# A change to a kernel

A Trainium2 kernel in raw Bass. Each change is traced through the code before it is run; then its result is given, and at the end why.

## The inputs

From the reference program:

~~~python
D_MODEL = 1024
BATCH = 1
SEQ = 256
DEPTH = 1
SSM_WIDTH = D_MODEL
SSM_GROUP = 16
SSM_GROUPS = SSM_WIDTH // SSM_GROUP
SSM_STATE = 64
SSM_CHUNK = 128
DT_MIN = 1e-3
DT_MAX = 1e-1
HEAD_DIM = 64
HEADS_PER_GROUP = D_MODEL // 128
DILATED_GROUPS = ((128, 1), (512, 4), (2048, 16))
N_DIL = len(DILATED_GROUPS)
ATTN_WIDTH = HEADS_PER_GROUP * HEAD_DIM
QKV_WIDTH = N_DIL * ATTN_WIDTH
ROPE_DIM = HEAD_DIM // 4
ROPE_THETA = 500000.0
Q_BLOCK = 128
NEG_INF = -1e30
EPS = 1e-6
SPLITS = (SSM_WIDTH, SSM_WIDTH, QKV_WIDTH, QKV_WIDTH, QKV_WIDTH, ATTN_WIDTH, D_MODEL, D_MODEL)
IN_WIDTH = sum(SPLITS)
HG_HEADS = 4
HG_DK = 128
HG_DV = 128
HG_WIDTH = HG_HEADS * HG_DK
HG_CHUNK = 64
DA_HEADS = 4
DA_HEAD = 64
DA_VDIM = 2 * DA_HEAD
DA_QK_WIDTH = DA_HEADS * 2 * DA_HEAD
DA_WIDTH = DA_HEADS * DA_VDIM
ROPE_THETA_2 = 10000.0
N_GROUPS = 4
EXPERTS_PER_GROUP = 8
N_EXPERTS = N_GROUPS * EXPERTS_PER_GROUP
TOP_K = 2
D_FF_EXPERT = 512
MOE_BLOCK = 128
def setup_inputs(seed=0):
    out = dict(first_inputs(seed))
    for name, value in second_inputs(seed + 1).items():
        if name != "x":
            out[name + "_2"] = value
    return out
def setup_inputs(seed=0):
    import zlib
    import numpy as np
    out = dict(_drawn_inputs(seed))
    spreads = {}
    factors = {'norm_w': 3.113,
     'lam_re': 200.0,
     'lam_im': 2.731,
     'b_re': 2.885,
     'b_im': 4.164,
     'c_im': 2.961,
     'q_norm_w': 3.795,
     'k_norm_w': 4.434,
     'hg_out_norm_2': 28.88,
     'da_k_norm_2': 15.481,
     'da_out_norm_2': 107.351,
     'b_router_group_2': 29.112,
     'b_router_expert_2': 31.856,
     'norm_mix_2': 2.956,
     'da_q_norm_2': 4.734,
     'norm_moe_2': 7.776}
    for name, (base, spread) in spreads.items():
        noise = np.random.default_rng([zlib.crc32(name.encode()), seed]).standard_normal(out[name].shape)
        drawn = base * np.exp(spread * noise) if base else spread * noise
        out[name] = __import__('jax').numpy.asarray(drawn.astype(out[name].dtype))
    for name, factor in factors.items():
        out[name] = (out[name] * factor).astype(out[name].dtype)
    return out
~~~

## The kernel

This version passes the check below. Parts that the changes do not touch are left out, as marked.

~~~python
import math
from contextlib import ExitStack
import numpy as np
import concourse.bass as bass
from concourse import mybir
F32 = mybir.dt.float32
I32 = mybir.dt.int32
ALU = mybir.AluOpType
ACT = mybir.ActivationFunctionType
AX = mybir.AxisListType
P = 128
T = 256
# ... lines 13 to 25 left out
ATT_TOKENS = np.arange(T).reshape(P, 2).T
CONST_AT = {}
# ... lines 28 to 34 left out
def constants():
    c = np.zeros((P, NCONST), np.float32)
# ... lines 37 to 39 left out
    p = np.arange(P)[:, None]
    put("ident", np.eye(P))
    for i in range(2):
        t, s = ATT_TOKENS[i][:, None], ATT_TOKENS.reshape(1, T)
        own = ATT_TOKENS[i][None, :]
        rows = [(s <= t) & (t - s <= 128), (own <= t) & ((t - own) % 4 == 0), (own <= t) & ((t - own) % 16 == 0)]
        put(f"mask{i}", np.concatenate([np.where(r, 0.0, NEG) for r in rows], 1))
    put("none", 0.0)
    put("causal", np.where(np.arange(P)[None, :] <= p, 0.0, NEG))
    put("tri64", (p % 64) <= np.arange(64)[None, :])
    put("slots", np.arange(1, 33) - PLACE0)
    put("upper", (p <= np.arange(P)[None, :]) - PLACE0 * np.eye(P))
    put("iota", np.arange(16)[None, :])
    put("chunk0", (np.arange(256) % 64 != 0)[None, :])
    put("inv_freq", (np.float32(500000.0) ** (-np.arange(0, 16, 2, dtype=np.float32) / np.float32(16)))[None, :])
    inv = np.float32(10000.0) ** (-np.arange(32, dtype=np.float32) / np.float32(32))
    ang = (p + P * np.arange(2)[None, :]).astype(np.float32)[:, :, None] * inv[None, None, :]
    put("cos2", np.cos(ang.astype(np.float32)).reshape(P, 64))
    put("sin2", np.sin(ang.astype(np.float32)).reshape(P, 64))
    put("halfpi", HALF_PI)
    put("eps", EPS)
    put("folds", np.array([-0.25, -0.5, -HALF_PI])[None, :])
    put("ones", 1.0)
    for n in (4, 8):
        put(f"lower{n}", -2.0 ** -126 * np.tri(n, n, -1).reshape(1, n * n))
# ... lines 65 to 97 left out
NSEM_RING = 8
UNIT = 4096
# ... lines 100 to 112 left out
def ssm_layout(inputs):
    par = np.empty((P, 3, 32), np.float32)
    for n, name in enumerate(("lam_re", "lam_im")):
        par[:, n] = inputs[name][0].reshape(32, 2, 64).transpose(1, 2, 0).reshape(P, 32)
    par[:, 2] = np.broadcast_to(inputs["log_dt"][0].reshape(32, 2, 1), (32, 2, 64)).transpose(1, 2, 0).reshape(P, 32)
    bt = np.zeros((2, 4, 2, 16, 8, 2, 64), np.float32)
    ct = np.zeros((2, 2, 64, 8, 4, 2, 16), np.float32)
    for n, part in enumerate(("re", "im")):
        b = inputs["b_" + part][0].reshape(8, 4, 2, 64, 16)
        c = inputs["c_" + part][0].reshape(8, 4, 2, 16, 64)
# ... lines 123 to 125 left out
    return par.reshape(P, 96), bt.reshape(2, P, 1024), ct.reshape(2, P, 1024)
def qk_columns(inputs):
    gains = np.concatenate([inputs["q_norm_w"][0], inputs["k_norm_w"][0]])
    gains = np.concatenate([np.ones((6, 16), np.float32), gains[:, 16:]], 1)
    return np.concatenate([gains, gains], 1).T
def qk_rows(inputs):
    gains = np.concatenate([inputs["q_norm_w"][0], inputs["k_norm_w"][0]])[:, :16]
    return np.broadcast_to(gains.reshape(1, 96), (P, 96))
def column_layout(inputs):
    return np.concatenate([inputs[name][0].reshape(KD, P).T for name in ("norm_w", "d_skip")], 1)
LAID_OUT = ("positions", "q_norm_w", "k_norm_w", "lam_re", "lam_im", "log_dt", "b_re", "b_im", "c_re", "c_im", "norm_w", "d_skip", "norm_mix_2")
FRONT = ([(f"u{n}", "w_in", W1COLS["u"] + 512 * n, 8) for n in range(2)]
# ... lines 138 to 148 left out
IN_UNITS = ("w_in", "w_glu", "w_ssm_out", "w_attn_out", "w_o", "w_in_2", "w_branch_hg_2", "w_branch_da_2", "w_out_2",
            "w1_2", "w3_2", "w2_2")
def front_units(inputs):
    units = np.empty((len(FRONT), P, UNIT), np.float32)
    for n, (_, name, c0, k) in enumerate(FRONT):
        w = inputs[name][0]
        w = w if c0 is None else w[:, c0:c0 + 512]
        if name == "w_in" and c0 < 1024:
            units[n] = w.reshape(k, P, 4, P).transpose(1, 2, 0, 3).reshape(P, UNIT)
        else:
            units[n] = w.reshape(k, P, -1).transpose(1, 0, 2).reshape(P, UNIT)
    return units
def wo_units(inputs):
    return inputs["w_o"][0].reshape(KD, P, 2, 512).transpose(2, 1, 0, 3).reshape(2, P, UNIT)
def expert_units(inputs):
    units = np.empty((8, 12, P, 4, 2, 512), np.float32)
    for m, name in enumerate(("w1_2", "w3_2")):
        w = inputs[name][0].reshape(8, 4, 4, 2, P, 512).transpose(0, 2, 4, 1, 3, 5)
        for half in range(2):
            units[:, 4 * half + 2 * m:4 * half + 2 * m + 2] = w[:, 2 * half:2 * half + 2]
# ... lines 169 to 175 stand in the diff
    with stack:
        def sb(name, shape, dt=F32):
            return stack.enter_context(nc.sbuf_tensor(name, shape, dt))
        def sem(name):
            return stack.enter_context(nc.semaphore(name))
        mem = sb("mem", [P, 6 * UNIT + 22528])
        ring = mem[:, 0:NSEM_RING * UNIT].rearrange("p (s n) -> p s n", s=NSEM_RING)
        area = mem[:, 6 * UNIT:]
        xres = sb("xres", [P, TT, D])
        xn = sb("xn", [P, TT, D])
        hT = sb("hT", [P, KD, T])
        con = sb("con", [P, NCONST])
        small = sb("small", [P, 972])
        psum = stack.enter_context(nc.psum_tensor("psum", [P, 8, 512], F32))
        banks = [psum[:, i, :] for i in range(8)]
        def C(name):
            a, w = CONST_AT[name]
            return con[:, a:a + w]
        ident = C("ident")
        halfpi, eps = C("halfpi"), C("eps")
        quarter_off, half_off, halfpi_off = (C("folds")[:, n:n + 1] for n in range(3))
        def carve(start, sizes):
            got, at = [], start
            for n in sizes:
                got.append(area[:, at:at + n])
                at += n
            assert at <= 22528, at
# ... lines 203 to 205 left out
        order = {u[0]: i for i, u in enumerate(FRONT)}
# ... lines 207 to 210 left out
        def load_unit(sp, n):
# ... lines 212 to 214 left out
            sp.dma_start(ring[:, s, :], A["front"][n]).then_inc(slot_loaded[s], 16)
        def unit_ready(pe, name):
# ... lines 217 to 219 left out
            return ring[:, n % SLOTS_BLOCKS, :].rearrange("p (k n) -> p k n", k=k)
        def project(pe, w, i, dst, lhs, c0=0):
# ... lines 222 to 225 left out
        def project_part(pe, w, i, dst, lhs, ks, c0=0):
            for k in ks:
                ins = pe.matmul(dst, lhs[:, k, P * i:P * i + P], w[:, k, c0:c0 + 512], start=(k == 0), stop=(k == lhs.shape[1] - 1))
            return ins
        def project_att(pe, w, i, dst):
            tokens = hT[:, :, :].rearrange("p k (j r) -> p k r j", r=2)
            for k in range(KD):
                ins = pe.matmul(dst, tokens[:, k, i], w[:, k, :], start=(k == 0), stop=(k == KD - 1))
            return ins
        def project_turned(pe, w, blocks, dst, rhs):
            nk = rhs.shape[1]
            for m in blocks:
                at = T * (m % 2)
                for k in range(nk):
                    ins = pe.matmul(dst[:, at:at + T], w[:, k, P * m:P * m + P], rhs[:, k, :], start=(k == 0), stop=(k == nk - 1))
            return ins
        def project_t(pe, w, m, dst, rhs):
            nk = rhs.shape[1]
            for k in range(nk):
# ... lines 245 to 250 stand in the diff
        FF = 512
        earlier_loads = [len(range(s, n_blocks, SLOTS_BLOCKS)) for s in range(SLOTS_BLOCKS)] + [0] * (NSEM_RING - SLOTS_BLOCKS)
        earlier_loads[4] += 1
        assert 2 * UNITS % NSEM_RING == 0
        AHEAD = UNITS
        IN_RING = {0: 4, 1: 5, 2: 6, 3: 7, 4: 3, 6: 0, 7: 1, 8: 2}
        QUADS = UNITS // 4
        first_loaded = sem("first_loaded")
        PAIR_SLOTS, QUAD_SLOTS = (4, 5, 6, 7, 3, 0), (4, 6, 3)
        pair_loaded, quad_loaded, right_loaded = [slot_loaded[s] for s in PAIR_SLOTS], [slot_loaded[s] for s in QUAD_SLOTS], slot_loaded[1]
        loads_ahead = [n + 1 for n in earlier_loads]
        sixth_sides = [hT[:, :, :].rearrange("p k t -> p (k t)"), area[:, 10240:12288]]
        eleventh, twelfth = area[:, 13312:17408], area[:, 18432:22528]
        sums_ = xn[:, :, :].rearrange("p i n -> p (i n)")
        tenth_parts = [area[:, 12288:13312], con[:, CONST_AT["mask0"][0]:CONST_AT["mask0"][0] + 1024], sums_[:, 0:1024], sums_[:, 1024:2048]]
        sixth_loaded, tenth_loaded, eleventh_loaded, twelfth_loaded = (sem(n) for n in (
            "sixth_loaded", "tenth_loaded", "eleventh_loaded", "twelfth_loaded"))
        def ring_slot(u):
            return u % NSEM_RING
        def load_double(sp, j, group, half):
            s = ring_slot(half * UNITS + 2 * j)
            at = 2 * UNIT * (j % 2)
            sp.dma_start(mem[:, UNIT * s:UNIT * s + 2 * UNIT], A["experts"][group, j // 2, :, at:at + 2 * UNIT]).then_inc(pair_loaded[j], 16)
        def load_quad(sp, j, group, half):
            s = ring_slot(half * UNITS + 4 * j)
            src = A["experts"][bass.ds(group, 1), j].rearrange("g p n -> p (g n)")
            sp.dma_start(mem[:, UNIT * s:UNIT * s + 4 * UNIT], src).then_inc(quad_loaded[j], 16)
        def load_last_two(sp, wait):
            s, last = (ring_slot(UNITS + m) for m in (10, 11))
            src = A["experts"][N_GROUPS - 1, QUADS - 1, :, 2 * UNIT:4 * UNIT]
            wait(10)
# ... lines 282 to 288 stand in the diff
            u = {there: unit for unit, there in IN_RING.items()}[slot]
            sp.dma_start(ring[:, slot, c], ahead_of(u, c)).then_inc(slot_loaded[slot], 16)
        def load_tenth(sp, q):
            sp.dma_start(tenth_parts[q], ahead_of(9, slice(1024 * q, 1024 * q + 1024))).then_inc(tenth_loaded, 16)
        def load_sixth(sp, side):
            sp.dma_start(sixth_sides[side], ahead_of(5, slice(2048 * side, 2048 * side + 2048))).then_inc(sixth_loaded, 16)
        work = mem[:, 4 * UNIT:6 * UNIT]
        phase = work[:, 0:1024].rearrange("p (b n) -> p b n", b=2)
        sin_t = work[:, 1024:2048].rearrange("p (b n) -> p b n", b=2)
        cos_t = work[:, 2048:3072].rearrange("p (b n) -> p b n", b=2)
        tmp_a, tmp_b = work[:, 3584:4096], work[:, 4096:4608]
        rot_re, rot_im = work[:, 4608:5120], work[:, 5120:5632]
        scanned = work[:, 5632:7680].rearrange("p (b a n) -> p b a n", b=2, a=2)
        scan_re, scan_im = scanned[:, :, 0, :], scanned[:, :, 1, :]
        pool_tmp = work[:, 7680:8192]
        uT_, BTr_, BTi_, CTr_, CTi_, fa_, fb_, Hr_, Hi_, ptmp2, qT_, kT_, v_ = carve(
            0, [2048, 1024, 1024, 1024, 1024, 512, 512, 1024, 1024, 512, 3072, 3072, 3072])
        uT = uT_.rearrange("p (j t) -> p j t", j=8)
        BTr, BTi = (b.rearrange("p (j s) -> p j s", j=8) for b in (BTr_, BTi_))
        CTr, CTi = (b.rearrange("p (j s) -> p j s", j=8) for b in (CTr_, CTi_))
# ... lines 309 to 404 left out
        ths_, tha_ = ring[:, 3, 0:2048], ring[:, 3, 2048:4096]
# ... lines 406 to 431 left out
        def first_piece(at, width):
            return A["first"][P * at:P * (at + width)].rearrange("(p n) -> p n", p=P)
        def sync_of_first_layer(sp):
            sp.dma_start(con[:, 0:NCONST1], first_piece(0, NCONST1)).then_inc(con_in, 16)
            for n in range(2):
                sp.dma_start(x_turned[:, 4 * n:4 * n + 4, :], first_piece(NCONST1 + 2048 * n, 1024)).then_inc(xT_in[n], 16)
                sp.dma_start(ring[:, 0, 1024 * n:1024 * n + 1024], first_piece(NCONST1 + 2048 * n + 1024, 1024)).then_inc(u_block_in[n], 16)
            sp.dma_start(ring[:, 0, 2048:4096], first_piece(NCONST1 + 4096, 2048)).then_inc(slot_loaded[0], 16)
            for n, dst in enumerate((BTr_, BTi_)):
# ... lines 441 to 452 left out
            def load(dst, src, **kw):
                sp.dma_start(dst, src, **kw).then_inc(par2_in, 16)
# ... lines 455 to 492 left out
        def scalar_of_first_layer(act):
# ... lines 494 to 508 left out
            def take_u(j):
                pj.to_read(act, PJ_U + j)
                pj.emptied(act.activation(uT[:, j, :], pj.tile(j)[:, 0:256], ACT.Copy), PJ_U + j)
            def folds(pr):
# ... lines 513 to 516 left out
                act.activation(decay[:, b, :, 1:256], bc(mag_c[:, 2 * pr:2 * pr + 2].unsqueeze(2), [P, 2, 255]), ACT.Copy)
# ... lines 518 to 552 left out
            for h in range(STEPS):
# ... lines 554 to 558 left out
                for d in dense_of(h):
# ... lines 560 to 569 left out
                    elif name[:-1] == "v":
# ... lines 571 to 573 left out
                    pj.emptied(act.activation(dst, pj.tile(s)[:, :], ACT.Copy), s)
# ... lines 575 to 584 left out
                    if s is not None and d == dense_of(h)[0]:
# ... lines 586 to 590 left out
                        tq.emptied(act.activation(dst[:, 2 * q:2 * q + 2, :].rearrange("p h t -> p (h t)"), tq.tile(s)[:, :], ACT.Copy,
                                                  scale=qk_col[:, w:w + 1]), s)
            gelu_tanh(1)
            for a in range(ATT_STEPS):
# ... lines 595 to 602 left out
                for w, s in enumerate(att_fills(a)):
                    tp.to_read(act, s)
                    tp.emptied(act.activation(pT[a % 2][:, w], tp.tile(s)[:, :], ACT.Copy), s)
# ... lines 606 to 629 left out
            pj.emptied(act.activation(first_product, pj.tile(PJ_WO)[:, :], ACT.Copy, scale=1.0 / 16), PJ_WO)
            for n, (s, i, c) in enumerate(((2, 0, 0), (4, 1, 1), (5, 0, 1), (6, 1, 0))):
# ... lines 632 to 634 left out
                if n == 2:
                    act.wait_ge(xT2_full, 1)
                    for k in range(4, 8):
                        act.activation(raw2[:, k, :], banks[4 + k // 2][:, 256 * (k % 2):256 * (k % 2) + 256], ACT.Copy,
# ... lines 639 to 642 left out
            act.activation(rows2, banks[2][:, 0:256], ACT.Copy).then_inc(rows2_ready, 1)
        def tensor_of_first_layer(pe):
# ... lines 645 to 652 left out
            def project_u(n, m):
# ... lines 654 to 657 left out
                w = ring[:, n, :].rearrange("p (m k n) -> p m k n", m=4, k=KD)
                s = PJ_U + 4 * n + m
                pj.to_fill(pe, s)
                for k in range(KD):
                    if s == 0:
                        pe.wait_ge(raw_ready, k + 1)
                    elif s == 2:
# ... lines 665 to 667 left out
            def inputs_of_two_pairs(j):
                if j >= 1:
                    pe.wait_ge(bu_free.sem, 2 * j)
                for n, BT in enumerate((BTr, BTi)):
# ... lines 672 to 675 left out
            def outputs_of_two_pairs(j):
# ... lines 677 to 681 left out
                for n, (CT, H) in enumerate(((CTr, Hr), (CTi, Hi))):
# ... lines 683 to 687 left out
            def scores(a):
                if a == 0:
                    pe.wait_ge(bu_free.sem, PAIRS)
                elif a >= 2:
                    pe.wait_ge(s_free.sem, a - 1)
                j, i = heads_and_tile(a)
                for g, at, keys in ((0, 0, slice(0, T)), (1, T, slice(P * i, P * i + P)), (2, T + P, slice(P * i, P * i + P))):
                    for w in range(2):
                        r = slice(64 * w, 64 * w + 64)
                        ins = pe.matmul(banks[4 + 2 * (a % 2) + w][:, at:at + keys.stop - keys.start],
# ... lines 698 to 739 left out
            def turn_p(a):
# ... lines 741 to 743 left out
                for w, s in enumerate(att_fills(a)):
# ... lines 745 to 748 left out
            def weigh_values(a):
# ... lines 750 to 754 left out
                for c, (tile, g) in enumerate(((0, 0), (1, 0), (i, 1), (i, 2))):
# ... lines 756 to 831 left out
        def vector_of_first_layer(dve):
# ... lines 833 to 898 left out
            def rope_angles():
# ... lines 900 to 906 left out
                c2 = float(np.float32(np.round((2 * math.pi - c1) * 2 ** 20) / 2 ** 20))
# ... lines 908 to 920 left out
            def rotate_and_scan(pr):
# ... lines 922 to 942 left out
                for part, (dst, src) in enumerate(((scan_re, rot_re), (scan_im, rot_im))):
                    if part:
                        dve.wait_ge(bu_free.sem, pr + 1)
                    ins = dve.tensor_tensor_scan(out=dst[:, b], data0=decay_[:, 512 * b:512 * b + 512], data1=src, initial=0.0,
# ... lines 947 to 1076 left out
            a11, a12, a21, a22 = (mT[:, k:k + 4, at:at + P] for at in (0, P) for k in (0, 4))
# ... lines 1078 to 1132 left out
        (PJ_HF, PJ_HQ, PJ_DQ, PJ_DK, PJ_HI, PJ_DV, PJ_HOG, PJ_O, PJ_DA, PJ_BHG, PJ_BDA, PJ_WOUT, PJ_END2) = (
            int(n) for n in PJ_END1 + np.cumsum([0, 4, 4, 7, 0, 7, 0, 2, 2, 8, 4, 4, 7]))
        def gate_fill(n):
            return PJ_DA + n
        TP_DK, TP_DQ, TP_KE, TP_ST, TP_DA, TP_DO, TP_R, TP_END2 = (
            int(n) for n in TP_END1 + np.cumsum([0, 2, 2, 2, 1, 10, 2, 4]))
# ... lines 1139 to 1193 left out
        def quarters(eng, left, right):
            return [unit_ready(eng, name)[:, 4 * half:4 * half + 4, :] for name in (left, right) for half in range(2)]
# ... lines 1196 to 1214 left out
        def turned_x(eng, s):
            i, c = QUARTERS_OF_X[s - TP_R]
            dst, src = hT[:, 4 * c:4 * c + 4, P * i:P * i + P], tp.tile(s).rearrange("p (k t) -> p k t", k=4)
            tp.to_read(eng, s)
            if s == TP_R + 3:
                mark(eng.tensor_copy(dst[:, 0:2], src[:, 0:2]), dve3)
                tp.emptied(eng.tensor_copy(dst[:, 2:4], src[:, 2:4]), s)
            else:
                tp.emptied(eng.activation(dst, src, ACT.Copy), s)
        xg_, sel_, selx_, selw_, selT_, th_, act_, hid_, hidT_, y_ = carve(
# ... lines 1225 to 1228 left out
        hidT = hidT_.rearrange("p (k s) -> p k s", k=4)
        misc = area[:, 17408:18376]
        taken = [0]
        def tile3(*shape):
            n = int(np.prod(shape))
# ... lines 1234 to 1236 left out
                ap = ap.rearrange("p (a b) -> p a b", a=shape[0])
            elif len(shape) == 3:
                ap = ap.rearrange("p (a b c) -> p a b c", a=shape[0], b=shape[1])
            return ap
        lg = tile3(2, 36)
        lgg, lge = lg[:, :, 0:4], lg[:, :, 4:36].rearrange("p i (g e) -> p i g e", g=4)
        gmax, gsum, gw = tile3(2), tile3(2), tile3(2)
        gexp, goh, grank = tile3(2, 4), tile3(2, 4), tile3(2, 4)
        gbeaten_, beaten_ = tile3(32), tile3(128)
        gbeaten = gbeaten_.rearrange("p (i e f) -> p i e f", i=2, e=4)
        beaten = beaten_.rearrange("p (i e f) -> p i e f", i=2, e=8)
        prodg_, eg, rank = tile3(64), tile3(2, 8), tile3(2, 8)
        prodg = prodg_.rearrange("p (i g e) -> p i g e", i=2, g=4)
        m1, m2nd, ediff, p1, p2 = (tile3(2) for _ in range(5))
        oh1, oh2, t8, w8 = (tile3(2, 8) for _ in range(4))
        wexp, none_and_chosen, place = tile3(2, 32), tile3(96), tile3(2, 36)
        aexp = none_and_chosen[:, 32:96].rearrange("p (i n) -> p i n", i=2)
        cmax, cnum, warm = tile3(1), tile3(1), tile3(1)
        sweeps = sb("sweeps", [P, 1], I32)
# ... lines 1256 to 1261 stand in the diff
        chosen, places_full, sweeps_ready = sem("chosen"), sem("places_full"), sem("sweeps_ready")
        unit_used = sem("unit_used")
        (sel_ready, selw_ready, gather_full, selT_full, selT_ready, xg_low, xg_high, th_ready, act_ready, hid_ready, hidT_full,
         hidT_ready, y_low, y_high, combined, added, shifted, out_done) = (sem(n) for n in (
             "sel_ready", "selw_ready", "gather_full", "selT_full", "selT_ready", "xg_low", "xg_high", "th_ready", "act_ready",
             "hid_ready", "hidT_full", "hidT_ready", "y_low", "y_high", "combined", "added", "shifted", "out_done"))
        def sweeps_over_groups(eng, group_body, before_sweep=None, after_sweeps=None):
            for half in range(2):
                group_body(half, half, None, half)
            eng.wait_ge(sweeps_ready, 1)
            more = eng.value_load(sweeps[0:1, 0:1], min_val=0, max_val=T // SLOTS - 1)
            with eng.If(more > 0):
                with eng.Fori(0, more) as s:
                    if before_sweep:
                        before_sweep(s)
                    with eng.Fori(0, N_GROUPS - 1, 2) as g:
                        group_body(s * N_GROUPS + g + 2, g, s, 0)
                        group_body(s * N_GROUPS + g + 3, g + 1, s, 1)
                if after_sweeps:
# ... lines 1281 to 1285 left out
            group_body(more * N_GROUPS + N_GROUPS - 1, N_GROUPS - 1, None, 1, last=True)
        def sync_of_experts(sp):
            def free_for(it, m):
                sp.wait_ge(unit_used, it * UNITS + (m - NSEM_RING + 1))
# ... lines 1290 to 1293 left out
            def load_pair(it, g):
                for half in range(2):
                    load_group(it + half, g + half, half)
            for u, loaded in ((0, first_loaded), (1, pair_loaded[0])):
                sp.wait_ge(unit_used, u + 1)
                sp.dma_start(ring[:, ring_slot(UNITS + u), :], A["experts"][1, 0, :, UNIT * u:UNIT * u + UNIT]).then_inc(loaded, 16)
            for j, used in ((1, 4), (2, 8), (3, 9), (4, 14), (5, 16)):
                sp.wait_ge(unit_used, used)
                load_double(sp, j, 1, 1)
            sp.wait_ge(sweeps_ready, 1)
            more = sp.value_load(sweeps[0:1, 0:1], min_val=0, max_val=T // SLOTS - 1)
            with sp.If(more > 0):
                with sp.Fori(0, more) as s:
                    with sp.Fori(0, N_GROUPS - 1, 2) as g:
                        load_pair(s * N_GROUPS + g + 2, g)
            with sp.Fori(2, N_GROUPS - 3, 2) as g:
                load_pair(more * N_GROUPS + g, g)
            load_group(more * N_GROUPS + N_GROUPS - 2, N_GROUPS - 2, 0)
            ending = more * N_GROUPS + N_GROUPS - 1
            load_group(ending, N_GROUPS - 1, 1, QUADS - 1)
# ... lines 1314 to 1323 stand in the diff
            act.activation(gexp, gexp, ACT.Exp)
            act.activation(ediff, ediff, ACT.Exp).then_inc(exp_out3, 1)
            def group(it, g, s, half, last=False):
                act.wait_ge(selT_full, it + 1)
                act.activation(selT_, banks[6][:, 0:256], ACT.Copy).then_inc(selT_ready, 1)
                act.wait_ge(unit_used, it * UNITS + 6)
                act.activation(th_, banks[0], ACT.Tanh, scale=0.5).then_inc(th_ready, 1)
                act.wait_ge(hidT_full, it + 1)
# ... lines 1332 to 1339 stand in the diff
                pe.matmul(banks[6][:, 0:256], ident, con[:, 0:256], start=True, stop=True)
            pe.wait_ge(chosen, 3)
            up, ones = C("upper"), C("ones")
            pe.matmul(banks[5][:, 0:64], up, none_and_chosen[:, 32:96], start=True, stop=False)
            pe.matmul(banks[5][:, 0:64], ones, none_and_chosen[:, 0:64], start=False, stop=True).then_inc(places_full, 1)
            pe.matmul(banks[7][:, 0:32], ones, aexp[:, 0, :], start=True, stop=False)
            pe.matmul(banks[7][:, 0:32], ones, aexp[:, 1, :], start=False, stop=True).then_inc(counts_full, 1)
            def unit_of_pair(it, half, m):
                if isinstance(it, int) and it == 1 and m == 0:
                    pe.wait_ge(first_loaded, 16)
                else:
                    s = PAIR_SLOTS[m // 2] if isinstance(it, int) else QUAD_SLOTS[m // 4]
                    pe.wait_ge(slot_loaded[s], it * 16 + 16 * loads_ahead[s])
                w = ring[:, ring_slot(half * UNITS + m), :].rearrange("p (e n) -> p e n", e=GROUP_OF)
                return [w[:, q] for q in range(GROUP_OF)]
            def unit_of_last_group(it, half, m):
                if m < 10:
                    return unit_of_pair(it, half, m)
# ... lines 1358 to 1364 stand in the diff
                    unit = twelfth
                elif not last:
# ... lines 1367 to 1375 stand in the diff
                    sides = [side.rearrange("p (e n) -> p e n", e=2) for side in sixth_sides]
                    return [sides[q // 2][:, q % 2] for q in range(GROUP_OF)]
                if u == 9:
                    pe.wait_ge(tenth_loaded, 64)
                    return tenth_parts
                if u == 10:
                    pe.wait_ge(eleventh_loaded, 16)
                    w = eleventh.rearrange("p (e n) -> p e n", e=GROUP_OF)
                else:
                    s = IN_RING[u]
                    pe.wait_ge(slot_loaded[s], 16 * loads_ahead[s])
                    w = ring[:, s, :].rearrange("p (e n) -> p e n", e=GROUP_OF)
                return [w[:, q] for q in range(GROUP_OF)]
            def group(it, g, s, half, last=False):
                first = isinstance(it, int)
                expert_unit = unit_of_first_group if first and it == 0 else unit_of_last_group if last else unit_of_pair
                if s is not None:
                    pe.wait_ge(shifted, s + 4)
                pe.wait_ge(sel_ready, it + 1)
                soon = first and it == 0
                def gather(ks):
                    for k in ks:
                        bank = banks[2 if soon and k < 2 else 4 + k // 4]
                        for i in range(2):
                            ins = pe.matmul(bank[:, P * (k % 4):P * (k % 4) + P], xres[:, i, P * k:P * k + P],
# ... lines 1401 to 1405 left out
                for m in range(8):
# ... lines 1407 to 1410 left out
                        gather(range(4, KD))
                    if m == 4:
                        pe.wait_ge(xg_high, it + 1)
                    w = expert_unit(it, half, m)
                    for kk in range(2):
                        k = 4 * (m // 4) + 2 * (m % 2) + kk
                        for q in range(GROUP_OF):
                            ins = pe.matmul(banks[m // 2 % 2][32 * q:32 * q + 32, :], xgT[:, k, 32 * q:32 * q + 32],
                                            w[q][:, FF * kk:FF * kk + FF], start=(k == 0), stop=(k == KD - 1), tile_position=(0, 32 * q))
                    ins.then_inc(unit_used, 1)
                    if m == 5:
                        if not soon:
                            pe.wait_ge(added, it * len(ADDITIONS))
                        pe.wait_ge(selw_ready, it + 1)
                        for i in range(2):
                            ins = pe.transpose(banks[6][:, P * i:P * i + P], selw_[:, P * i:P * i + P], ident)
                        ins.then_inc(selT_full, 1)
                pe.wait_ge(hid_ready, it + 1)
                for k in range(4):
                    ins = pe.transpose(banks[7][:, P * k:P * k + P], hid_[:, P * k:P * k + P], ident)
# ... lines 1431 to 1438 stand in the diff
                        k = 2 * (m % 2) + kk
                        for q in range(GROUP_OF):
                            r = slice(32 * q, 32 * q + 32)
                            if m < 10:
# ... lines 1443 to 1467 stand in the diff
                    if n < 4:
                        pe.wait_ge(added, it * len(ADDITIONS) + n - 1)
                    add_up(n)
            sweeps_over_groups(pe, group, after_sweeps=lambda: pe.wait_ge(restored, 2))
        def vector_of_experts(dve):
            dve.wait_ge(var3_done, 1)
            step = lambda ins: link(dve, ins, dve3)
            step(dve.reciprocal(rstd3, rstd3))
            dve.memset(none_and_chosen[:, 0:32], 0.0).then_inc(chosen, 1)
            dve.memset(place[:, :, EXPERTS:EXPERTS + GROUP_OF], 0.0).then_inc(shifted, 1)
            b2 = lambda ap, n: bc(ap.unsqueeze(2), [P, 2, n])
            for i in range(2):
                dve.wait_ge(logits_full, i + 1)
                step(dve.scalar_tensor_tensor(out=lg[:, i], in0=banks[4 + i][:, 0:36], scalar=rstd3[:, i:i + 1], in1=biasr,
                                              op0=ALU.mult, op1=ALU.add))
            def ranks(out, x, n, lower, beats):
                other, own = bc(x.unsqueeze(2), [P, 2, n, n]), bc(x.unsqueeze(3), [P, 2, n, n])
                step(dve.tensor_tensor(beats, other, own, ALU.subtract))
                least = bc(lower.rearrange("p (e f) -> p e f", e=n).unsqueeze(1), [P, 2, n, n])
                step(dve.tensor_tensor(beats, beats, least, ALU.is_gt))
# ... lines 1488 to 1510 left out
            def take(k, n, bank, signal):
                dve.tensor_tensor(xgT[:, k:k + n, :], bank[:, P * (k % 4):P * (k % 4 + n)].rearrange("p (k s) -> p k s", k=n),
# ... lines 1513 to 1516 left out
            select(slice(0, GROUP_OF), counted).then_inc(sel_formed, 1)
# ... lines 1518 to 1541 left out
            step(dve.tensor_scalar(cnum, cmax, 1.0 / SLOTS, (SLOTS - 1) / SLOTS - (SLOTS - 1) / (2 * SLOTS) - 1.0, ALU.mult, ALU.add))
            step(dve.tensor_scalar(cnum, cnum, ROUND, ROUND, ALU.add, ALU.subtract))
            dve.tensor_copy(sweeps[:, :], cnum).then_inc(sweeps_ready, 1)
            def group(it, g, s, half, last=False):
                four = bass.ds(g * GROUP_OF, GROUP_OF)
                dve.wait_ge(sel_ready, it + 1)
                if s is not None:
                    dve.wait_ge(shifted, s + 4)
                dve.tensor_tensor(selw, sel, bc(wexp[:, :, four].unsqueeze(3), [P, 2, 4, SLOTS]), ALU.mult).then_inc(selw_ready, 1)
                if not (isinstance(it, int) and it == 0):
                    take_gathered(it, 0, xg_low)
                take_gathered(it, 1, xg_high)
                dve.wait_ge(selw_ready, it + 1)
                select(bass.ds((g + 1) * GROUP_OF, GROUP_OF)).then_inc(sel_formed, 1)
                dve.wait_ge(sel_formed, it + 2)
                scale_selection().then_inc(sel_ready, 1)
                dve.wait_ge(th_ready, it + 1)
                dve.scalar_tensor_tensor(out=act_, in0=th_, scalar=1.0, in1=banks[0], op0=ALU.add, op1=ALU.mult).then_inc(act_ready, 1)
                dve.wait_ge(act_ready, it + 1)
                dve.wait_ge(unit_used, it * UNITS + 8)
# ... lines 1562 to 1571 stand in the diff
                step(dve.tensor_scalar(place[:, :, 0:EXPERTS], place[:, :, 0:EXPERTS], float(SLOTS), None, ALU.subtract))
                select(slice(0, GROUP_OF)).then_inc(moved, 1)
                dve.wait_ge(moved, s + 1)
                scale_selection().then_inc(shifted, 1)
            def first_places():
                step(dve.tensor_copy(place[:, :, 0:EXPERTS], first_place))
                select(slice(2 * GROUP_OF, 3 * GROUP_OF)).then_inc(restored, 1)
                dve.wait_ge(restored, 1)
                scale_selection().then_inc(restored, 1)
                dve.wait_ge(restored, 2)
            sweeps_over_groups(dve, group, next_places, first_places)
        scope = ExitStack()
        block = scope.enter_context(nc.Block())
        @block.sync
        def _(sp):
            sync_of_first_layer(sp)
            sp.wait_ge(m_done, 4)
            load_ahead(sp, 3)
            load_tenth(sp, 1)
            sp.wait_ge(lam_in, 1)
            def load_router(dst, src, **kw):
                sp.dma_start(dst, src, **kw).then_inc(router_in, 16)
# ... lines 1594 to 1600 left out
            sp.dma_start(twelfth, ahead_of(UNITS - 1)).then_inc(twelfth_loaded, 16)
            for n in range(n_units1 + SLOTS_BLOCKS, n_blocks):
# ... lines 1603 to 1608 left out
                elif FRONT[n][0] == "gda1":
# ... lines 1610 to 1613 left out
                elif FRONT[n][0] == "bda":
                    sp.wait_ge(ds_full, 8)
                    load_ahead(sp, 4, slice(2048, 4096))
                elif FRONT[n][0] == "wout1":
# ... lines 1618 to 1624 left out
            sp.dma_start(eleventh, ahead_of(UNITS - 2)).then_inc(eleventh_loaded, 16)
# ... lines 1626 to 1637 left out
        def _(act):
# ... lines 1639 to 1642 left out
            for h in range(4):
                pj.to_read(act, PJ_HQ + h)
                pj.emptied(act.activation(hq_t[:, h, :], pj.tile(PJ_HQ + h)[:, 0:256], ACT.Copy), PJ_HQ + h)
            act.wait_ge(f_ready, 1)
            act.activation(b_, f_, ACT.Ln).then_inc(ln_ready, 1)
            def evacuate(dst, s):
                pj.to_read(act, s)
                pj.emptied(act.activation(dst, pj.tile(s)[:, :], ACT.Copy), s)
# ... lines 1651 to 1661 left out
            def evacuate_turned(dst, first, n, scale=1.0):
                for s in range(first, first + n):
                    tp.to_read(act, s)
                    at = 512 * (s - first)
                    tp.emptied(act.activation(dst[:, at:at + 512], tp.tile(s)[:, :], ACT.Copy, scale=scale), s)
# ... lines 1667 to 1676 left out
            for a, h, q, nk in da_pieces():
# ... lines 1678 to 1697 left out
                act.activation(daT_sb[a % 2][:, 0:nk], tp.tile(da_turned(a))[:, 0:nk], ACT.Copy).then_inc(daT_ready, 1)
# ... lines 1699 to 1701 left out
            for n, last in enumerate((2, 4, 5, 6)):
                i, c = QUARTERS_OF_X[n]
                pj.after_read(act, PJ_WOUT + last)
# ... lines 1705 to 1718 left out
        def _(pe):
# ... lines 1720 to 1730 left out
            for m in range(4):
                s = PJ_HF + m
                pj.to_fill(pe, s)
                for n, k in enumerate((4, 5, 6, 7, 0, 1, 2, 3)):
# ... lines 1735 to 1748 left out
            def project_all(names, first, lhs):
                for n, name in enumerate(names):
# ... lines 1751 to 1790 left out
            for i in range(2):
                for h, c in ((h, 2 * i + odd) for h in range(4) for odd in range(2)):
                    half = slice(64 * (c % 2), 64 * (c % 2) + 64)
                    at = 64 * (2 * h + c // 2)
                    ins = pe.matmul(tp.tile(TP_ST)[half, at:at + 64], krel[:, h, 64 * c:64 * c + 64], qrel[:, h, 64 * c:64 * c + 64],
# ... lines 1796 to 1822 left out
            def da_scores(a, h, q, nk):
                if a == 0:
                    pe.wait_ge(state_done.sem, 3)
                elif a >= 2:
# ... lines 1827 to 1925 left out
        def _(dve):
            vector_of_first_layer(dve)
            dve.wait_ge(rows2_ready, 1)
            for h in range(4):
                pj.to_read(dve, PJ_HF + h)
                pj.emptied(dve.tensor_tensor(hf_raw[:, h, :], pj.tile(PJ_HF + h)[:, 0:256], rows2, ALU.mult), PJ_HF + h)
                if h == 1:
                    dve.wait_ge(hT2_ready, 1)
                    a11, a12, a21, a22 = (hT[:, k:k + 4, at:at + P] for at in (0, P) for k in (0, 4))
# ... lines 1935 to 2021 left out
            for dst, src in ((e3_, k_), (e2_, k_), (e1_, hq_), (e4_, hq_)):
                link(dve, dve.tensor_tensor(dst, dst, src, ALU.mult), prod_ready)
# ... lines 2024 to 2111 left out
            a11, a12, a21, a22 = (m2T[:, k:k + 4, at:at + P] for at in (0, P) for k in (0, 4))
# ... lines 2113 to 2115 left out
            for n in range(4):
# ... lines 2117 to 2130 left out
                elif n == 2:
# ... lines 2132 to 2137 left out
            def add_product(n, x, scale, last=True):
                pj.to_read(dve, PJ_WOUT + n)
                ins = dve.scalar_tensor_tensor(out=x, in0=pj.tile(PJ_WOUT + n)[:, :], scalar=scale, in1=x, op0=ALU.mult, op1=ALU.add)
                if last:
                    pj.emptied(ins, PJ_WOUT + n)
                    pj.after_read(dve, PJ_WOUT + n)
            add_product(0, x12, -0.5, last=False)
            add_product(0, x22, -0.5, last=False)
# ... lines 2146 to 2159 left out
def kernel(**inputs):
# ... lines 2161 to 2164 left out
    source = {name: np.asarray(inputs[name]) for name in INPUTS}
    laid_out = {name: a for name, a in source.items() if name not in LAID_OUT and name not in IN_UNITS}
    xT = source["x"][0].reshape(T, 2, KD // 2, P).transpose(1, 3, 2, 0)
# ... lines 2168 to 2172 left out
    for name, a in laid_out.items():
        a = np.ascontiguousarray(a)
# ... lines 2175 to 2178 left out
    for name, a in (("qk_rows", qk_rows(source)), ("qk_columns", qk_columns(source)), ("columns", column_layout(source)), ("ssm_par", par), ("norm_mix", source["norm_mix_2"][0].reshape(KD, P).T)):
        at, width = CONST_AT[name]
        first[:, at:at + width] = a
    pieces = [first[:, 0:NCONST1]] + [a for n in range(2) for a in (xT[n], u_first[:, 1024 * n:1024 * n + 1024])] + [u_first[:, 2048:4096]]
    arrays["in_first"] = np.concatenate([np.ascontiguousarray(a, dtype=np.float32).reshape(-1) for a in pieces])
    aps["first"] = nc.dram_tensor("in_first", arrays["in_first"].shape, F32, kind="ExternalInput").ap()
# ... lines 2185 to 2190 left out
~~~

## The check

Each version is built for the chip and then run in the instruction-level simulator with its race detector on. The run must end, and the outputs must be finite and agree with the reference within bounds. A version can fail by a data race, a semaphore race, a deadlock, NaN or inf, wrong values, a read of memory that it has not written, or a refusal by the build. The simulator fills memory that was never written with NaN and refuses most reads of bytes that still belong to an earlier tile. The race detector takes semaphore waits and drains, with what follows from them, as order. Queue order serves between TensorE's matmuls and transposes, except in the row-tile case below; on another engine it does not order a compute instruction's write after an earlier compute instruction's read, whatever the distance. It also counts as data races, when nothing orders them, two engines on one PSUM bank and 32-partition quadrant, reads included; two matmuls from different row tiles of one tiling mode into one bank and quadrant; and two Pool instructions in which different Q7 cores both read or both write the same 16 partitions, the cores being counted from each operand's start partition. A wait on an engine's compute instruction covers its earlier compute instructions. Most reads of SBUF or PSUM bytes last written under another tensor's name are refused, padding included.

## Change 1, to the kernel above

~~~diff
--- before.py
+++ after.py
@@ -169,7 +169,8 @@
     w = inputs["w2_2"][0].reshape(8, 4, 2, 2, P, 2, 512)
     units[:, 8:12] = w.transpose(0, 5, 2, 4, 1, 3, 6).reshape(8, 4, P, 4, 2, 512)
     last = units[:, 11].reshape(8, P, 4, 2, 2, 256).transpose(0, 1, 4, 2, 3, 5)
-    units[:, 11] = last.reshape(8, P, 4, 2, 512)
+    right = last[:, :, 1].reshape(8, P, 4, 2, 2, 128).transpose(0, 1, 4, 2, 3, 5)
+    units[:, 11] = np.stack([last[:, :, 0].reshape(8, P, 2048), right.reshape(8, P, 2048)], 2).reshape(8, P, 4, 2, 512)
     return units.reshape(8, 3, 4, P, UNIT).transpose(0, 1, 3, 2, 4).reshape(8, 3, P, 4 * UNIT)
 def build(nc, A, out):
     stack = ExitStack()
@@ -245,6 +246,7 @@
                 ins = pe.matmul(dst, w[:, k, P * m:P * m + P], rhs[:, k, :], start=(k == 0), stop=(k == nk - 1))
             return ins
         ADDITIONS = [(0, 0, 512), (1, 0, 512), (0, 512, 256), (1, 512, 256), (0, 768, 256), (1, 768, 256)]
+        LAST_ADDITIONS = ADDITIONS[0:4] + [(0, 768, 128), (1, 768, 128), (0, 896, 128), (1, 896, 128)]
         left_loaded, left_full, restored = sem("left_loaded"), sem("left_full"), sem("restored")
         EXPERTS, GROUP_OF, SLOTS = 32, 4, 32
         N_GROUPS, UNITS = EXPERTS // GROUP_OF, 12
@@ -282,7 +284,8 @@
             sp.dma_start(ring[:, s, :], src[:, 0:UNIT]).then_inc(first_loaded, 16)
             wait(11)
             sp.dma_start(ring[:, last, 0:2048], src[:, UNIT:UNIT + 2048]).then_inc(left_loaded, 16)
-            sp.dma_start(ring[:, last, 2048:4096], src[:, UNIT + 2048:2 * UNIT]).then_inc(right_loaded, 16)
+            for c, loaded in ((2048, right_loaded), (3072, twelfth_loaded)):
+                sp.dma_start(ring[:, last, c:c + 1024], src[:, UNIT + c:UNIT + c + 1024]).then_inc(loaded, 16)
         def ahead_of(u, c=slice(0, UNIT)):
             return A["experts"][0, u // 4, :, UNIT * (u % 4) + c.start:UNIT * (u % 4) + c.stop]
         def load_ahead(sp, slot, c=slice(0, UNIT)):
@@ -1256,6 +1259,8 @@
         first_place = tile3(2, 32)
         def total(n):
             return banks[6 + n] if n < 2 else banks[4 + n][:, 0:256] if n < 4 else banks[n - 2][:, 0:256]
+        def last_total(n):
+            return total(n) if n < 4 else banks[n - 2][:, 0:128]
         counts_full = sem("counts_full")
         dve3, sel_formed, moved = Signal(sem("dve_step3")), sem("sel_formed"), sem("moved")
         exp_in3, exp_out3 = sem("exp_in3"), sem("exp_out3")
@@ -1314,10 +1319,10 @@
             free_for(ending, 9)
             load_double(sp, 4, N_GROUPS - 1, 1)
             load_last_two(sp, lambda m: free_for(ending, m))
-            for m, (i, at, width) in enumerate(ADDITIONS):
+            for m, (i, at, width) in enumerate(LAST_ADDITIONS):
                 sp.wait_ge(added, (more * N_GROUPS + N_GROUPS - 1) * len(ADDITIONS) + m + 1)
                 sp.dma_start(out[0, P * i:P * i + P, at:at + width], xn[:, i, at:at + width]).then_inc(out_done, 16)
-            sp.wait_ge(out_done, 16 * len(ADDITIONS))
+            sp.wait_ge(out_done, 16 * len(LAST_ADDITIONS))
         def scalar_of_experts(act):
             act.activation(warm, eps, ACT.Exp)
             act.wait_ge(exp_in3, 2)
@@ -1332,8 +1337,14 @@
                 act.activation(hidT_, banks[7], ACT.Copy, scale=0.5).then_inc(hidT_ready, 1)
                 act.wait_ge(left_full, it + 1)
                 act.activation(y_[:, 512:768], banks[3][:, 0:256], ACT.Copy).then_inc(y_high, 1)
-                act.wait_ge(unit_used, it * UNITS + 12)
-                act.activation(y_[:, 768:1024], banks[1][:, 0:256], ACT.Copy).then_inc(y_high, 1)
+                if last:
+                    act.wait_ge(left_full, it + 2)
+                    act.activation(y_[:, 768:896], banks[1][:, 0:128], ACT.Copy).then_inc(y_high, 1)
+                    act.wait_ge(unit_used, it * UNITS + 12)
+                    act.activation(y_[:, 896:1024], banks[0][:, 0:128], ACT.Copy).then_inc(y_high, 1)
+                else:
+                    act.wait_ge(unit_used, it * UNITS + 12)
+                    act.activation(y_[:, 768:1024], banks[1][:, 0:256], ACT.Copy).then_inc(y_high, 1)
             sweeps_over_groups(act, group)
         def tensor_of_experts(pe):
             for n in range(6):
@@ -1358,7 +1369,7 @@
                 pe.wait_ge(first_loaded, 32)
                 w = ring[:, ring_slot(half * UNITS + m), :].rearrange("p (e n) -> p e n", e=GROUP_OF)
                 return [w[:, q] for q in range(GROUP_OF)]
-            def half_of_last(it, half, side, last):
+            def half_of_last(it, half, side, last, quarter=0):
                 unit = ring[:, ring_slot(half * UNITS + UNITS - 1), :]
                 if isinstance(it, int) and it == 0:
                     pe.wait_ge(twelfth_loaded, 16)
@@ -1367,9 +1378,13 @@
                     unit_of_pair(it, half, UNITS - 1)
                 elif side == 0:
                     pe.wait_ge(left_loaded, 16)
+                elif quarter == 0:
+                    pe.wait_ge(right_loaded, 16 + 16 * loads_ahead[1])
                 else:
-                    pe.wait_ge(right_loaded, 16 + 16 * loads_ahead[1])
-                return unit[:, 2048 * side:2048 * side + 2048].rearrange("p (e n) -> p e n", e=GROUP_OF)
+                    pe.wait_ge(twelfth_loaded, 32)
+                if side == 0:
+                    return unit[:, 0:2048].rearrange("p (e k n) -> p e k n", e=GROUP_OF, k=2)
+                return unit[:, 2048:4096].rearrange("p (c e k n) -> p e k c n", c=2, e=GROUP_OF, k=2)
             def unit_of_first_group(it, half, u):
                 if u == 5:
                     pe.wait_ge(sixth_loaded, 32)
@@ -1431,8 +1446,8 @@
                 ins.then_inc(hidT_full, 1)
                 pe.wait_ge(hidT_ready, it + 1)
                 def add_up(n):
-                    i, at, width = ADDITIONS[n]
-                    pe.matmul(total(n), selT_[:, P * i:P * i + P], y_[:, at:at + width], start=True, stop=True).then_inc(combined, 1)
+                    i, at, width = (LAST_ADDITIONS if last else ADDITIONS)[n]
+                    pe.matmul((last_total if last else total)(n), selT_[:, P * i:P * i + P], y_[:, at:at + width], start=True, stop=True).then_inc(combined, 1)
                 for m in range(8, 11):
                     w = expert_unit(it, half, m)
                     for kk in range(2):
@@ -1443,25 +1458,37 @@
                                 ins = pe.matmul(banks[2][r, :], hidT[:, k, r], w[q][:, 512 * kk:512 * kk + 512],
                                                 start=(k == 0), stop=(k == 3), tile_position=(0, 32 * q))
                             else:
-                                for side, bank in enumerate((3, 1)):
-                                    c = 512 * kk + 256 * side
-                                    ins = pe.matmul(banks[bank][r, 0:256], hidT[:, k, r], w[q][:, c:c + 256],
+                                for bank, at, n in ((3, 0, 256), (1, 256, 128), (0, 384, 128)) if last else ((3, 0, 256), (1, 256, 256)):
+                                    c = 512 * kk + at
+                                    ins = pe.matmul(banks[bank][r, 0:n], hidT[:, k, r], w[q][:, c:c + n],
                                                     start=(k == 0), stop=False, tile_position=(0, 32 * q))
                     ins.then_inc(unit_used, 1)
                     if m == 9:
                         pe.wait_ge(selT_ready, it + 1)
                         pe.wait_ge(y_low, it + 1)
                         add_up(0)
-                for side, bank in enumerate((3, 1)):
-                    if side:
-                        add_up(1)
-                    w = half_of_last(it, half, side, last)
+                def last_products(sums, w):
                     for kk in range(2):
                         for q in range(GROUP_OF):
                             r = slice(32 * q, 32 * q + 32)
-                            ins = pe.matmul(banks[bank][r, 0:256], hidT[:, 2 + kk, r], w[:, q, 256 * kk:256 * kk + 256],
+                            ins = pe.matmul(sums[r], hidT[:, 2 + kk, r], w[:, q, kk],
                                             start=False, stop=(kk == 1), tile_position=(0, 32 * q))
-                    ins.then_inc(*((unit_used, 1) if side else (left_full, 1)))
+                    return ins
+                last_products(banks[3][:, 0:256], half_of_last(it, half, 0, last)).then_inc(left_full, 1)
+                add_up(1)
+                if last:
+                    pe.wait_ge(y_high, it * 2 + 1)
+                    for n in (2, 3):
+                        pe.wait_ge(added, it * len(ADDITIONS) + n - 1)
+                        add_up(n)
+                    for c in range(2):
+                        w = half_of_last(it, half, 1, last, c)[:, :, :, c]
+                        last_products(banks[1 - c][:, 0:128], w).then_inc(unit_used if c else left_full, 1)
+                        pe.wait_ge(y_high, it * 2 + 2 + c)
+                        for n in (4 + 2 * c, 5 + 2 * c):
+                            add_up(n)
+                    return
+                last_products(banks[1][:, 0:256].rearrange("p (c n) -> p c n", c=2), half_of_last(it, half, 1, last)).then_inc(unit_used, 1)
                 for n in range(2, 6):
                     if n % 2 == 0:
                         pe.wait_ge(y_high, it * 2 + n // 2)
@@ -1562,10 +1589,10 @@
                 dve.tensor_tensor(hid_, act_, banks[1], ALU.mult).then_inc(hid_ready, 1)
                 dve.wait_ge(unit_used, it * UNITS + 10)
                 dve.tensor_copy(y_[:, 0:512], banks[2]).then_inc(y_low, 1)
-                for n, (i, at, width) in enumerate(ADDITIONS):
+                for n, (i, at, width) in enumerate(LAST_ADDITIONS if last else ADDITIONS):
                     dst, x = xn[:, i, at:at + width], xres[:, i, at:at + width]
                     dve.wait_ge(combined, it * len(ADDITIONS) + (n + 1))
-                    dve.tensor_tensor(dst, x if isinstance(it, int) and it == 0 else dst, total(n), ALU.add).then_inc(added, 1)
+                    dve.tensor_tensor(dst, x if isinstance(it, int) and it == 0 else dst, (last_total if last else total)(n), ALU.add).then_inc(added, 1)
                 if not last:
                     dve.wait_ge(added, it * len(ADDITIONS) + len(ADDITIONS))
             def next_places(s):
~~~

### Trace

1. The hunks in order.
 - `expert_units`: the right half of unit 11 goes from (e, kk, 256) to (c, e, kk, 128).
 - `LAST_ADDITIONS`: eight entries, the last four 128 wide.
 - `load_last_two`: the right 2048 columns arrive as two DMAs, on `right_loaded` and `twelfth_loaded`.
 - `last_total`: totals 4 to 7 are 128 columns of banks 2 to 5.
 - Sync tail: eight output DMAs.
 - Scalar: the last group copies y in two 128-column parts, from banks 1 and 0.
 - Tensor: `half_of_last` takes a quarter, unit 10 splits over banks 3, 1 and 0, and the closing products and additions split.
 - Vector: eight additions in the last group.

2. Layout. `last` has axes (8, P, side, e, kk, 256). `last[:, :, 1]` is (8,P,4,2,256), reshaped to (8,P,4,2,2,128) as (g,p,e,kk,c,n); transpose (0,1,4,2,3,5) gives (g,p,c,e,kk,n). Flattened it has 2048 columns: c stride 1024, e stride 256, kk stride 128. `np.stack(..., 2)` on two (8,P,2048) arrays gives (8,P,2,2048), left first. The left half keeps (e, kk, 256). The reader takes `"p (e k n) -> p e k n"` on the left with n=256, and `"p (c e k n) -> p e k c n"` on the right with n=128. These match.

3. Non-last groups. `w[:, q, kk]` is [P, 2, 128] with c stride 1024. The output is `banks[1][:, 0:256].rearrange(c=2)[r]`, [32, 2, 128]. The later axes are element steps within a partition and both shapes hold 256 columns in the same order. On the left, `w[:, q, kk]` is [P,256] against `sums[r]` [32,256]. Slicing only dim 0 of the three-dimensional AP leaves a three-dimensional AP, legal for a matmul's output.

4. DMA of the right half. `src` is columns 2*UNIT to 4*UNIT of a quad; unit 11 starts at UNIT in it. Old columns were UNIT+2048 to 2*UNIT. New pieces are UNIT+2048..UNIT+3072 and UNIT+3072..UNIT+4096, to ring columns 2048 and 3072. All of the half is covered. `wait(11)` precedes them on the same queue.

5. Is `twelfth_loaded` ambiguous? The first load gives 16 and the tensor engine waits 16 in group 0. The new load gives 32, and the wait is 32. The new DMA is issued after `free_for(ending, 11)`, that is `unit_used` at ending*12+4; with ending at least 7 this follows the tensor engine's group 0 wait for 16. Only one DMA is in flight on it. `right_loaded` is slot 1's semaphore, with one increment as before and the same threshold. The wait at 16 in group 0 cannot be met by the later one.

6. `left_full`. Non-last groups give one increment each: after group it, it+1. For the last group the left product gives it+1 and c=0 gives it+2. Scalar waits it+1, then it+2. All increments come from the tensor engine in order. c=1 increments `unit_used`, reaching it*12+12: units 0–10 give eleven, and this the twelfth. That agrees.

7. `y_high`. Before the last group there are 2*it. In the last group: columns 512–767 give 2it+1, 768–895 give 2it+2, 896–1023 give 2it+3. The tensor engine waits 2it+1, then 2it+2+c. These agree. `y_` is one buffer, and previous reads of columns 768–1023 by the former group's additions 4 and 5 precede `combined` and later waits, as before; the scalar's first copy waits `left_full` it+1, set after the tensor engine's earlier matmuls.

8. Bank 0 as accumulator in the last group. Bank 0 holds the first projection (m 0–3). Its readers are scalar `th_` and vector `act_`. The tensor engine writes bank 0 at m=10, after `hidT_ready` it+1. That chains from `hidT_full`, from `hid_ready`, from the vector's `hid_`, which waits `act_ready`; and `act_ready` follows `th_ready`. Both reads are done. Bank 1's read is `hid_` itself, covered too.

9. Does `start` at bank 0 disturb another group? At m=10, k runs over 0 and 1 with start=(k == 0). Banks 3, 1 and 0 each hold one group per quadrant; each q writes its own quadrant. Bank 0's closing matmuls use start=False. Columns 0:128 at bank 0 match `banks[1 - c][:, 0:128]` with c=1. Weights: at=384, n=128 corresponds to y columns 896–1023; at=256 to 768–895. These agree with `512 + ...`.

10. PSUM for totals. Totals 0,1 are banks 6,7; 2,3 are banks 4,5 columns 0:256; last totals 4..7 are banks 2,3,4,5 columns 0:128. Does total 4 overwrite bank 2 too early? Bank 2's reader is the vector's `y_low` copy, which `add_up(0)` waits on. Total 5 in bank 3: scalar read bank 3 before y_high 2it+1, waited. Total 6 in bank 4: total 2's reader is the vector's addition 2 and must finish first. Total 7 in bank 5: addition 3 must finish first.

11. What orders totals 6 and 7? The waits printed in the last path are `added` at it*6+n-1 for n=2,3, giving it*6+1 and it*6+2: additions 0 and 1. For c=1 the only waits are `twelfth_loaded` 32, then `y_high` 2it+3, then `add_up(6)` into bank 4. No wait there asks `added` it*6+3. Can `y_high` imply it? Scalar waits only `left_full` and `unit_used`, both from the tensor engine. Nothing there comes from the vector's addition 2.

12. Could another chain cover it? The sync engine waits `added` it*6+3 for its output DMA, but signals only `out_done`, after the loads. The `twelfth_loaded` DMA was issued earlier, so it carries no such order. The matmul `add_up(6)` writes bank 4 columns 0:128, all partitions, while the vector's addition 2 reads bank 4 columns 0:256. On the tensor side the sequence is add_up(2), add_up(3), products c=0, add_up(4), add_up(5), products c=1, add_up(6). The waits between are y_high 2it+2 and 2it+3 only.

13. Why were the old waits n-1 for n=2,3? Totals 2 and 3 lie in banks 4 and 5, whose earlier contents were gathered data; the old loop with `if n < 4` waited nothing for n=4,5 since banks 2 and 3 were fresh. The new indices 6 and 7 reuse banks within the group, so that reasoning does not extend to them. Likewise `add_up(7)` against addition 3 in bank 5.

14. Remaining counts. `combined` is it*6+n+1 up to 8, `added` up to it*6+8; sync's waits match m+1, and `out_done` is 8*16. In `sweeps_over_groups` the last group comes last, so the extra counts upset nothing later. In `half_of_last` group 0 still waits 16. The `pe` early `return` skips only the old loop.

15. Weighing. Layout, counts, semaphores and banks 0 to 3 close. The unordered pair is `add_up(6)`'s write of bank 4 against addition 2's read, and `add_up(7)` on bank 5 against addition 3. In time the vector probably reads earlier, so values would likely be right, but a detector that takes waits and drains, with what follows from them, as order should report it. The Trainium skill's PSUM page asks that PSUM be semaphore-guarded by bank and quadrant, and no printed line guards this pair. The forecast is a data race on PSUM bank 4.

Verdict before the run: it fails with a data race (chance of passing: 10 in 100).

### Result

The version passed the check.

## Why change 1 passed

A near version failed with a data race:

~~~text
PsumBankConflict: PSUM bank conflict (core 0): PE WRITE(psum) and the earlier DVE READ(psum) both use PSUM bank 2, partitions 0-31, and nothing orders them: the earlier instruction is DVE instruction #760 and engine PE is only synchronized with DVE instructions through #757.
Prior Instruction I-7041 : DVE TensorTensor wait:S[combined]>=R[DVE_tmp_7038] out=[dt.float32@xn_set+768:[[2048, 128], [1, 128]]] in=[dt.float32@xn_set+768:[[2048, 128], [1, 128]], dt.float32@psum_set+1024:[[4096, 128], [1, 128]]] op=AluOpType.add  update:S[added]++1
[cut]
~~~

From that version to this one:

~~~diff
--- before.py
+++ after.py
@@ -1261,5 +1261,5 @@
             return banks[6 + n] if n < 2 else banks[4 + n][:, 0:256] if n < 4 else banks[n - 2][:, 0:256]
         def last_total(n):
-            return total(n) if n < 4 else banks[2 + n % 2][:, 128 * (n // 2 - 2):128 * (n // 2 - 2) + 128]
+            return total(n) if n < 4 else banks[n - 2][:, 0:128]
         counts_full = sem("counts_full")
         dve3, sel_formed, moved = Signal(sem("dve_step3")), sem("sel_formed"), sem("moved")
~~~

The place most likely to break is the last group's reuse of PSUM banks by eight totals. `total(n)` gives `banks[6 + n]` for n < 2 and `banks[4 + n][:, 0:256]` for n = 2, 3, so totals 0 to 3 sit in banks 6, 7, 6, 7. That reuse is covered by `pe.wait_ge(added, it * len(ADDITIONS) + n - 1)`, which waits for additions 0 and 1.

The deciding line is `banks[n - 2][:, 0:128]`: totals 4 to 7 take banks 2, 3, 4, 5, one each, so none needs a further `added` wait. Bank 2's earlier read is covered by `y_low`, bank 3's by `y_high` it*2+1. The gathered data in banks 4 and 5 is covered by `pe.wait_ge(xg_high, it + 1)`.

The near version's `banks[2 + n % 2]` put totals 4 and 6 both in bank 2, at different columns. The message's read, `xn_set+768` with `psum_set+1024`, is addition 4 on bank 2. If each addition counts as one instruction, DVE #760 is addition 4 and #757 is addition 1, the last one waited for, so the writer is likely `add_up(6)`. The rule is in the check and in the Trainium skill's PSUM page: conflicts go by bank and quadrant, not by column.

On a chip. No chip run of this version is shown, and a pass in the simulator leaves that open.

The trace in hindsight. The forecast was wrong. Step 10 stated that totals "2,3 are banks 4,5 columns 0:256". The expression `banks[4 + n][:, 0:256] if n < 4` was never evaluated: n = 2 gives bank 6 and n = 3 gives bank 7. The trace misread the 4 as the bank itself.

Steps 11 and 12 then looked for an order between `add_up(6)` and addition 2, which share no bank: total 6 is in bank 4, total 2 in bank 6. Step 15's verdict rests on that pair.

Step 13 is also false. The `if n < 4` wait on `added` n-1 exists because totals 2 and 3 reuse the banks of totals 0 and 1; that wait should have contradicted the assumed banks, since additions 0 and 1 read banks 6 and 7. The passing version has neither fault. What remained to close for banks 4 and 5 was the gather, which `xg_high` at m == 4 orders. The layout and semaphore count steps hold. Step 8's chain of waits for bank 0 holds too, but its "(m 0–3)" is false: `banks[m // 2 % 2]` puts m 0, 1, 4 and 5 in bank 0. Step 12's list of waits is short: `added`, `right_loaded` and `twelfth_loaded` waits also stand between `add_up(2)` and `add_up(6)`. Step 14 is wrong that the early `return` skips only the old loop: it also skips the `last_products` call on `banks[1][:, 0:256]`, which the last group replaces by two calls of 128 columns.

To carry over. When a change adds PSUM totals to a rotation of banks, evaluate the bank expression for every index, write the sequence out, and check that each reuse of a bank and quadrant has a wait on the earlier reader, even where the columns differ.
